# A change to a kernel

A Trainium2 kernel in raw Bass. Each change is traced through the code before it is run; then its result is given, and at the end why.

## The inputs

From the reference program:

~~~python
D_MODEL = 1024
BATCH = 1
SEQ = 256
DEPTH = 2
N_A_LAYERS = DEPTH // 2
N_B_LAYERS = DEPTH - N_A_LAYERS
CHUNK = 128
A_EXPAND = 2
A_WIDTH = A_EXPAND * D_MODEL
A_GROUPS = 16
A_GROUP_DIM = A_WIDTH // A_GROUPS
HEAD_DIM = 64
N_Q_HEADS = D_MODEL // HEAD_DIM
N_KV_HEADS = max(1, N_Q_HEADS // 8)
Q_PER_KV = N_Q_HEADS // N_KV_HEADS
B_WIDTH = N_Q_HEADS * HEAD_DIM
KV_WIDTH = N_KV_HEADS * HEAD_DIM
WINDOW = 128
ROPE_THETA = 10000.0
EPS = 1e-5
DEPTH_2 = 1
N_HEADS_NA = 8
N_HEADS_DIL = 8
D_NA = N_HEADS_NA * HEAD_DIM
D_DIL = N_HEADS_DIL * HEAD_DIM
D_MIX = D_NA + D_DIL
GRID_W = 64
NA_ROWS_MAX = 8
NA_COLS = 16
DIL_CONFIGS = ((128, 1), (512, 4), (2048, 16))
Q_BLOCK = 128
PEER_HEADS = 8
PEER_NKEYS = 128
PEER_N = PEER_NKEYS * PEER_NKEYS
PEER_DKEY = 256
PEER_TOPK = 16
PEER_TOKEN_BLOCK = 128
EPS_2 = 1e-6
_drawn_inputs = setup_inputs
def setup_inputs(seed=0):
    out = dict(first_inputs(seed))
    for name, value in second_inputs(seed + 1).items():
        if name != "x":
            out[name + "_2"] = value
    return out
def setup_inputs(seed=0):
    import zlib
    import numpy as np
    out = dict(_drawn_inputs(seed))
    spreads = {}
    factors = {'a_norm_g': 2.884,
     'a_ln_g': 7.664,
     'a_ln_b': 7.675,
     'a_bs': 3.901,
     'kv_norm_g': 5.844,
     'b_kv': 2.689,
     'b_norm_g': 5.599,
     'b_bq': 6.683,
     'b_sinks': 2.951,
     'norm1_g_2': 3.843,
     'na_rpb_2': 2.723,
     'out_norm_na_g_2': 60.495,
     'out_norm_dil_g_2': 57.524,
     'final_g_2': 22.632,
     'norm2_g_2': 15.012}
    for name, (base, spread) in spreads.items():
        noise = np.random.default_rng([zlib.crc32(name.encode()), seed]).standard_normal(out[name].shape)
        drawn = base * np.exp(spread * noise) if base else spread * noise
        out[name] = __import__('jax').numpy.asarray(drawn.astype(out[name].dtype))
    for name, factor in factors.items():
        out[name] = (out[name] * factor).astype(out[name].dtype)
    return out
~~~

## The kernel

This version passes the check below. Parts that the changes do not touch are left out, as marked.

~~~python
from contextlib import ExitStack
import numpy as np
import concourse.bass as bass
from concourse import mybir
# ... lines 5 to 10 stand in the diff
P = 128
T = 256
NT = T // P
D = 1024
KC = D // P
# ... lines 16 to 18 left out
HD = 64
NPAIR = 8
NMOD = 6 * D // P
NK = 128
PH = 8
TOPK = 16
NEG = -1e30
EPS_A = 1e-5
EPS_B = 1e-6
RING = 4
# ... lines 29 to 37 left out
TOP = 20
EARLY = TOP + T // 8
C_U = C_WQ + 2 * PH
C_V1 = C_U + EARLY
C_UV = C_V1 + EARLY
LATE = NK - EARLY
# ... lines 44 to 49 left out
ROWS = [TOPK // (a + 1) for a in range(TOPK)]
STARTS = [sum(ROWS[:a]) for a in range(TOPK)]
NCAND = sum(ROWS)
class Chain:
    def __init__(self, eng, sem):
        self.eng, self.sem, self.n = eng, sem, 0
    def mark(self, ins):
        self.n += 1
        ins.then_inc(self.sem, 1)
        return self.n
    def after(self, n):
        self.eng.wait_ge(self.sem, n)
    def __call__(self, ins):
        self.after(self.mark(ins))
def up(c, g=None, per=1):
    return c if g is None else g * per + c
# ... lines 66 to 76 left out
def two_block_kernel(nc, stream, xT, vecs, cI, cB, rows, wsT, adaT, att_bias, skT, spill, out):
    with ExitStack() as ctx:
        def sb(name, shape, dt=F32):
            return ctx.enter_context(nc.sbuf_tensor(name, shape, dt))
        def sem(name):
            return ctx.enter_context(nc.semaphore(name))
        raw = sb("raw", [P, RING, CW])
        WH = sb("WH", [P, RING, CW], F32R)
        WL = sb("WL", [P, RING, CW], F32R)
# ... lines 86 to 88 left out
        ident, iota = idio[:, 0:P], idio[:, P:2 * P]
# ... lines 90 to 92 left out
        tmp = [sb(f"tmp{i}", [P, T]) for i in range(6)]
# ... lines 94 to 96 left out
        hot_more = sb("hot_more", [P, 6 * NK])
        base = nc.sbuf_base
        A = sb("A", [P, NK, T])
        assert nc.lookup_mloc(A).addr == base and nc.lookup_mloc(wvH).addr == base_wv
# ... lines 101 to 107 stand in the diff
            assert off + int(np.prod(shape[1:])) * 4 <= T * NK * 4, name
            return nc.alloc_sbuf_tensor_at(name, shape, dt, offset=base + off)
        x = at("x", 0, [P, KC, T])
        uR = at("uR", 8, [P, 2, T])
# ... lines 112 to 127 left out
        R = at("R", 120.5, [P, 2, T])
# ... lines 129 to 144 left out
        t3 = at("t3", 96, [P, 2, T])
        gr2 = at("gr2", 98, [P, 2, T])
        th = at("th", 100, [P, 2, T])
        F = at("F", 68, [P, KC, T])
# ... lines 149 to 174 stand in the diff
        fgr = at("fgr", 12, [P, D])
        yo = at("yo", 16, [P, NT, D])
        sqf = at("sqf", 24, [P, NT, D])
        modT, mod = small[:, 0:NMOD], small[:, NMOD:2 * NMOD]
# ... lines 179 to 181 left out
        small_es = small[:, 128:136].rearrange("p (a k) -> p a k", a=2)
        small_den = small[:, 136:144].rearrange("p (a k) -> p a k", a=2)
        small_rc = small[:, 144:152].rearrange("p (a k) -> p a k", a=2)
        mv = small[:, 152:156]
# ... lines 186 to 191 stand in the diff
        ada_in = [sem(f"ada_in{i}") for i in range(2)]
        bias_in = [sem(f"bias_in{i}") for i in range(2)]
        ada_used = sem("ada_used")
        dve_link, act_link = sem("dve_link"), sem("act_link")
        sum_ready, psn_ready, m_ready, root_ready, r_ready = (
            sem("sum_ready"), sem("psn_ready"), sem("m_ready"), sem("root_ready"), sem("r_ready"))
        rt_ready, rtok_ready = sem("rt_ready"), sem("rtok_ready")
        ones_ready, cb_ready = sem("ones_ready"), sem("cb_ready")
        sq_ready, sacc_done, x_ready = sem("sq_ready"), sem("sacc_done"), sem("x_ready")
        xg_ready, xh_ready, xl_ready = sem("xg_ready"), sem("xh_ready"), sem("xl_ready")
        yf_ready, yh_ready, yl_ready = sem("yf_ready"), sem("yh_ready"), sem("yl_ready")
        v_out, st_done = sem("v_out"), sem("st_done")
        ln_m, ln_root, xhat_ready = sem("ln_m"), sem("ln_root"), sem("xhat_ready")
        ws_ready, vs_ready, sv_mm = sem("ws_ready"), sem("vs_ready"), sem("sv_mm")
        ur_ready, th_ready = sem("ur_ready"), sem("th_ready")
        gr_ready, sg_ready, svb_ready = sem("gr_ready"), sem("sg_ready"), sem("svb_ready")
        k_ready, v_ready = sem("k_ready"), sem("v_ready")
        qb_ready, rope_mm, rope_s, rope_c, q_ready = (
            sem("qb_ready"), sem("rope_mm"), sem("rope_s"), sem("rope_c"), sem("q_ready"))
        s_mm, s_ready, mx_ready, negm_ready, dsk_ready = (
            sem("s_mm"), sem("s_ready"), sem("mx_ready"), sem("negm_ready"), sem("dsk_ready"))
        p_ready, es_ready, den_ready, rc_ready = sem("p_ready"), sem("es_ready"), sem("den_ready"), sem("rc_ready")
        pt_mm, pt_ready, o_mm, on_ready, ot_mm, ot_done = (
            sem("pt_mm"), sem("pt_ready"), sem("o_mm"), sem("on_ready"), sem("ot_mm"), sem("ot_done"))
        gate_ready = sem("gate_ready")
        qt_ready, sc_mm, sc_ready, sc_used = sem("qt_ready"), sem("sc_mm"), sem("sc_ready"), sem("sc_used")
        tr_mm, spill_done = sem("tr_mm"), sem("spill_done")
# ... lines 219 to 225 stand in the diff
            sem("gelu_ready"), sem("w_ready"), sem("wh_ready"), sem("wl_ready"))
        fin_in, fy_ready, fsum_ready, out_ready, out_done = (
            sem("fin_in"), sem("fy_ready"), sem("fsum_ready"), sem("out_ready"), sem("out_done"))
        ada_sum, ln_r, t_ready, mxs_ready, mt_ready = (
            sem("ada_sum"), sem("ln_r"), sem("t_ready"), sem("mxs_ready"), sem("mt_ready"))
        vg_ready, mg_ready, acc_clear, diag_ready = (
            sem("vg_ready"), sem("mg_ready"), sem("acc_clear"), sem("diag_ready"))
        block = ctx.enter_context(nc.Block())
        @block.sync
        def _(sp):
# ... lines 236 to 245 left out
            def row(lo, n):
                return rows[lo:lo + n].partition_broadcast(P)
# ... lines 248 to 252 left out
            sp.dma_start(cb[:, :], row(0, D)).then_inc(c_in, 16)
# ... lines 254 to 256 left out
            later = ([(ws[:, :, :], wsT, a_in)], [(lng[:, :, :].rearrange("p g n -> p (g n)"), row(D, AW), a_in)],
                     [(lnb[:, :, :].rearrange("p g n -> p (g n)"), row(D + AW, AW), a_in)],
                     [(bsb[:, :, :].rearrange("p g n -> p (g n)"), row(D + 2 * AW, AW), a_in)],
                     [(cBt[:, :], cB, b_in), (bvb[:, :], row(D + 3 * AW, P), b_in),
                      (sinkb[:, :, :].rearrange("p m k -> p (m k)"), row(D + 3 * AW + P, 32), b_in)])
            for k, loads in enumerate(later):
                for j in range(RING):
                    load(RING * (k + 1) + j)
                    if j == 1:
                        for dst, src, done in loads:
                            sp.dma_start(dst, src).then_inc(done, 16)
# ... lines 268 to 279 left out
            sp.dma_start(fgr[:, :], row(D + 3 * AW + P + 32, D)).then_inc(fin_in, 16)
# ... lines 281 to 283 left out
            sp.wait_ge(out_done, 16 * NT)
        def fours(eng, n, step):
            for j in range(4):
                step(j)
# ... lines 288 to 296 stand in the diff
            return 4 + 2 * (e % 2)
        ROUNDS = T // 8
        @block.scalar
        def _(act):
            link = Chain(act, act_link)
            ada_pairs = adaT.rearrange("(g j) p n -> j p g n", j=2)
            bias_pairs = att_bias.rearrange("(g j) p n -> j p g n", j=2)
            def load_ada(n, g=None):
                act.wait_ge(ada_used, up(n - 1, g, 2))
                src = adaT[n:n + 1].rearrange("a p n -> p a n") if g is None else ada_pairs[n % 2][:, bass.ds(g + n // 2, 1), :]
                act.dma_start(ada[:, n % 2:n % 2 + 1, :], src).then_inc(ada_in[n % 2], 16)
            def load_bias(m, g=None):
                act.wait_ge(s_ready, up(8 + m - 1, g, 2))
                src = att_bias[m:m + 1].rearrange("a p n -> p a n") if g is None else bias_pairs[m % 2][:, bass.ds(g + m // 2, 1), :]
                act.dma_start(bias[:, m % 2:m % 2 + 1, :], src).then_inc(bias_in[m % 2], 16)
            def hi(c, g=None):
# ... lines 313 to 316 left out
                act.activation(WH[:, slot, :], raw[:, slot, :], ACT.Copy).then_inc(h_done, 1)
# ... lines 318 to 322 left out
            for kc in range(KC):
                act.wait_ge(xg_ready, kc + 1)
                act.activation(X1H[:, kc, :], xg0[:, kc, :], ACT.Copy).then_inc(xh_ready, 1)
# ... lines 326 to 330 left out
            def v_step(q, g=None):
# ... lines 332 to 335 left out
                for t in range(NT):
                    act.activation(tiles(V[:, t, :].rearrange("p (q n) -> p q n", n=T), q, g, 2),
                                   ps[:, q % 2 * 2 + t:q % 2 * 2 + t + 1, 0:T], ACT.Copy,
# ... lines 339 to 352 left out
            def y_high(n, g=None):
                act.wait_ge(yf_ready, up(n + 1, g, 2))
                act.activation(tiles(YH, n, g, 2), tmp[4 + n % 2][:, :].unsqueeze(1), ACT.Copy).then_inc(yh_ready, 1)
# ... lines 356 to 460 left out
            def x1_high(n0):
                for kc in range(KC):
                    act.wait_ge(xg_ready, n0 + kc + 1)
                    act.activation(X1H[:, kc, :], F[:, kc, :], ACT.Copy).then_inc(xh_ready, 1)
# ... lines 465 to 469 left out
            def v2_step(q, g):
                hi(C_V2 + 2 * q + 3, g)
                act.wait_ge(chunk_done, up(C_V2 + 2 * q + 2, g, 4))
                for t in range(NT):
                    act.activation(tiles(vC[:, t, :].rearrange("p (q n) -> p q n", n=T), q, g, 2),
                                   ps[:, q % 2 * 2 + t:q % 2 * 2 + t + 1, 0:T], ACT.Copy).then_inc(v_out, 1)
# ... lines 476 to 479 left out
            def mix_step(m, g=None):
                if m < 8:
# ... lines 482 to 484 left out
                    act.activation(qs[:, m % 2, :], ps[:, m % 2, 0:T], ACT.Copy).then_inc(qt_ready, 1)
# ... lines 486 to 497 left out
            def norm_high(k):
                for n in range(4 * k, 4 * k + 4):
                    act.wait_ge(yf_ready, AG + 8 + n + 1)
                    act.activation(YH[:, n, :], FY[:, n, :], ACT.Copy).then_inc(yh_ready, 1)
# ... lines 502 to 522 left out
            for i in range(4):
                link(act.activation(xtok[:, i // 2, i % 2 * 512:i % 2 * 512 + 512], ps[:, 4 + i, :], ACT.Copy))
            act.dma_start(spill[:, 0:NT * D], xtok[:, :, :].rearrange("p t n -> p (t n)")).then_inc(spill_done, 16)
            act.wait_ge(tr_mm, 2)
            for i in range(2):
                link(act.activation(g2b[:, i * 512:i * 512 + 512], ps[:, 2 + i, :], ACT.Copy))
            act.dma_start(spill[:, NT * D:NT * D + D], g2b[:, :]).then_inc(spill_done, 16)
            def qt_out(n, g=None):
                act.wait_ge(chunk_done, up(C_WQ + 1 + n, g, 4))
                if g is not None or n >= 2:
                    act.wait_ge(sc_mm, up(n - 1, g, 4))
                act.activation(qt[:, n % 2, :], ps[:, n % 2, 0:T], ACT.Copy).then_inc(qt_ready, 1)
# ... lines 535 to 541 stand in the diff
                hi(C_WQ + 3 + n, g)
                qt_out(n, g)
                if g is not None or n >= 1:
                    sc_out(n - 1, g)
            for n in range(4):
# ... lines 547 to 550 left out
            def early_step(j, g=None):
                hi(C_U + 3 + j, g)
                act.wait_ge(chunk_done, up(C_U + j + 1, g, 4))
                act.activation(tiles(A, j, g, 4), ps[:, j % 2:j % 2 + 1, 0:T], ACT.Gelu).then_inc(gelu_ready, 1)
                if g is None and j == 0:
                    sc_out(2 * PH - 1)
            fours(act, TOP, early_step)
# ... lines 558 to 574 stand in the diff
            def gelu_round(m):
                j, n = TOP + m, min(T, 8 * (m + 2))
# ... lines 577 to 583 stand in the diff
            hot_second(0)
            for e in range(ROUNDS):
# ... lines 586 to 594 stand in the diff
            def early_down(j, g=None):
                if g is not None or j >= 2:
                    act.wait_ge(chunk_done, up(C_V1 + j - 1, g, 4))
                act.activation(wvH[:, j % 2:j % 2 + 1, :], tiles(A, j, g, 4), ACT.Copy).then_inc(wh_ready, 1)
                hi(C_V1 + 3 + j, g)
            fours(act, EARLY, early_down)
            def gelu(i, g=None):
# ... lines 602 to 604 left out
                act.activation(tmp[i % 2][:, :], ps[:, i % 2, 0:T], ACT.Gelu).then_inc(gelu_ready, 1)
            def w_high(i, g=None):
                act.wait_ge(w_ready, up(i + 1, g, 2))
                act.wait_ge(chunk_done, up(C_UV + 2 * i - 1, g, 4))
                act.activation(wvH[:, i % 2, :], tmp[2 + i % 2][:, :], ACT.Copy).then_inc(wh_ready, 1)
# ... lines 610 to 634 left out
        def _(dve):
            link = Chain(dve, dve_link)
            def lo(c, g=None):
# ... lines 638 to 641 left out
                dve.tensor_tensor(WL[:, slot, :], raw[:, slot, :], WH[:, slot, :].bitcast(F32),
                                  ALU.subtract).then_inc(l_done, 1)
            def ada_tile(n, g=None):
# ... lines 645 to 647 left out
                dve.tensor_tensor_reduce(ada[:, n % 2, :], ada[:, n % 2, :], cb[:, :], 1.0, 0.0,
                                         ALU.mult, ALU.add, st2).then_inc(ada_sum, 1)
                dve.wait_ge(ada_sum, up(n + 1, g, 2))
                dve.tensor_copy(column(modT, n, g, 2), st2).then_inc(ada_used, 1)
            def newton(y, m, t, last):
                link(dve.tensor_tensor(t, y, y, ALU.mult))
                link(dve.tensor_tensor(t, t, m, ALU.mult))
                link(dve.tensor_scalar(t, t, -0.5, 1.5, ALU.mult, ALU.add))
                dve.tensor_tensor(y, y, t, ALU.mult).then_inc(last, 1)
            def rms(k, width, eps, sums):
                dve.wait_ge(psn_ready, k + 1)
                dve.tensor_scalar(nm[:, :], sums, 1.0 / width, eps, ALU.mult, ALU.add).then_inc(m_ready, 1)
# ... lines 660 to 790 left out
            def soft_in(p, g, sinks):
# ... lines 792 to 801 left out
                ins = dve.scalar_tensor_tensor(out=s[:, :, :].rearrange("p (h t) k -> p h (t k)", h=2),
# ... lines 803 to 893 left out
            def modulated(k, gains, shifts):
# ... lines 895 to 899 left out
                for kc in range(KC):
                    dve.wait_ge(mt_ready, k * KC + kc + 1)
                    dve.tensor_scalar(F[:, kc, :], F[:, kc, :], shifts[:, kc:kc + 1], None, ALU.add).then_inc(xg_ready, 1)
                for kc in range(KC):
                    dve.wait_ge(xh_ready, (3 + k) * KC + kc + 1)
                    dve.tensor_tensor(X1L[:, kc, :], F[:, kc, :], X1H[:, kc, :].bitcast(F32),
                                      ALU.subtract).then_inc(xl_ready, 1)
# ... lines 907 to 936 left out
            link(dve.tensor_tensor(mod[:, 32:48], modT[:, 32:48], vec[:, V_ADAB + 32:V_ADAB + 48], ALU.add))
            link(dve.tensor_scalar(s2, mod[:, 32:40], 1.0, None, ALU.add))
# ... lines 939 to 952 left out
            def cout_step(n, g):
                lo(C_COUT + 3 + n, g)
                dve.wait_ge(chunk_done, up(C_COUT + n + 1, g, 4))
                dve.scalar_tensor_tensor(out=tiles(x, n, g, 4), in0=ps[:, n % 2:n % 2 + 1, 0:T],
                                         scalar=column(mod[:, 16:24], n, g, 4), in1=tiles(x, n, g, 4),
                                         op0=ALU.mult, op1=ALU.add).then_inc(x_ready, 1)
            with dve.Fori(0, 2) as g:
                for n in range(4):
                    cout_step(n, g)
            dve.wait_ge(bias_in[0], (NPAIR // 2 + 1) * 16)
            dve.tensor_tensor(diags[:, :, :], ident.unsqueeze(1).broadcast_to([P, KC, P]),
# ... lines 964 to 998 stand in the diff
                    vb, ib = vb.broadcast_to([P, R16, b - a]), ib.broadcast_to([P, R16, b - a])
                link.mark(dve.tensor_tensor(cand[:, :, at0:at0 + w], va, vb, ALU.add))
                link.mark(dve.scalar_tensor_tensor(out=cid[:, :, at0:at0 + w], in0=ia, scalar=float(NK), in1=ib,
                                                   op0=ALU.mult, op1=ALU.add))
            link.after(link.n)
# ... lines 1004 to 1033 stand in the diff
                gates = ps[:, gate_bank(e):gate_bank(e) + 2, :].rearrange("p b (t n) -> p (b t) n", t=4)
                done = A[:, 0:in_place(e), 8 * e:8 * e + 8].rearrange("p j t -> p t j")
                dve.tensor_tensor(done, done, gates[:, :, 0:in_place(e)], ALU.mult).then_inc(gm_ready, 1)
            def product_round(m):
# ... lines 1038 to 1056 stand in the diff
            product_round(ROUNDS - 2)
            product_round(ROUNDS - 1)
            dve.wait_ge(gm_ready, ROUNDS)
            dve.wait_ge(prod_ready, ROUNDS)
            dve.wait_ge(l_done, C_V1 + 3)
            def early_down(j, g=None):
# ... lines 1063 to 1065 left out
                dve.tensor_tensor(wvL[:, j % 2:j % 2 + 1, :], tiles(A, j, g, 4),
                                  wvH[:, j % 2:j % 2 + 1, :].bitcast(F32), ALU.subtract).then_inc(wl_ready, 1)
                lo(C_V1 + 3 + j, g)
            fours(dve, EARLY, early_down)
            def gated(i, g=None):
# ... lines 1071 to 1073 left out
                dve.tensor_tensor(tmp[2 + i % 2][:, :].unsqueeze(1), tmp[i % 2][:, :].unsqueeze(1),
                                  tiles(A, EARLY + i, g, 2), ALU.mult).then_inc(w_ready, 1)
            def w_low(i, g=None):
                dve.wait_ge(wh_ready, up(EARLY + i + 1, g, 2))
                dve.wait_ge(chunk_done, up(C_UV + 2 * i - 1, g, 4))
                dve.tensor_tensor(wvL[:, i % 2, :], tmp[2 + i % 2][:, :], wvH[:, i % 2, :].bitcast(F32),
                                  ALU.subtract).then_inc(wl_ready, 1)
# ... lines 1081 to 1101 left out
            for t in range(NT):
# ... lines 1103 to 1105 left out
                dve.tensor_tensor(yo[:, t, :], yo[:, t, :], xt2[:, t, :], ALU.add).then_inc(fy_ready, 1)
            dve.wait_ge(fsum_ready, NT)
            dve.tensor_scalar(st0, fsum, 1.0 / D, EPS_B, ALU.mult, ALU.add).then_inc(ln_m, 1)
# ... lines 1109 to 1116 left out
        def _(pool):
# ... lines 1118 to 1122 left out
            def v_affine(n, g=None):
                if g is not None or n >= 2:
                    pool.wait_ge(sv_mm, up(n - 1, g, 2))
                src = Vg[:, n] if g is None else \
# ... lines 1127 to 1158 left out
            def add_square(k, acc, g=None):
# ... lines 1160 to 1162 left out
                pool.tensor_tensor(acc, acc, tmp[4][:, :], ALU.add).then_inc(sacc_done, 1)
# ... lines 1164 to 1166 left out
            def rope(i, dst, waits, g=None):
# ... lines 1168 to 1174 left out
                pool.tensor_tensor(dst, t3[:, k, :], tmp[2 + k][:, :], ALU.add).then_inc(q_ready, 1)
# ... lines 1176 to 1187 left out
            with pool.Fori(0, KC) as g:
                for k, (acc, square) in enumerate(((tmp[5], tmp[4]), (tmp[2], tmp[3]))):
                    pool.wait_ge(sq_ready, up(8 + k + 2, g, 2))
                    pool.wait_ge(sacc_done, up(8 + k, g, 2))
                    pool.tensor_tensor(acc[:, :], acc[:, :], square[:, :], ALU.add).then_inc(sacc_done, 1)
# ... lines 1193 to 1203 left out
            pool.wait_ge(l_done, C_WQ + 3)
            def pool_low(c, g=None):
                slot = c % RING
                pool.wait_ge(h_done, up(c + 1, g, RING))
# ... lines 1208 to 1224 stand in the diff
            pe.wait_ge(c_in, 32)
            def product(out_ap, stat, mov, k0=0, first=True, last=True):
                sH, sL, mH, mL = (*stat, *mov)
                for kc in range(KC):
                    for i, (a, b) in enumerate(((sH, mH), (sH, mL), (sL, mH))):
                        mm = pe.matmul(out_ap, a(kc), b(kc), start=(first and kc == 0 and i == 0),
                                       stop=(last and kc == KC - 1 and i == 2))
                return mm
# ... lines 1233 to 1238 left out
            def feature_tile(c, g, bank, XH, XL, k0=0, first=True, last=True):
                pe.wait_ge(l_done, up(c + 1, g, RING))
                mm = product(ps[:, bank, 0:T], (weight(WH, c % RING), weight(WL, c % RING)),
                             (acts(XH, k0), acts(XL, k0)), first=first, last=last)
                mm.then_inc(chunk_done, 1)
            def token_tiles(c, g, bank, XH, XL, n):
                pe.wait_ge(l_done, up(c + n, g, RING))
                for t in range(NT):
# ... lines 1247 to 1251 left out
                    mm = product(o, (x_tile(XH), x_tile(XL)),
                                 (weight(WH, c % RING, n), weight(WL, c % RING, n)))
                mm.then_inc(chunk_done, n)
# ... lines 1255 to 1257 left out
            def turn_rms(k):
                pe.wait_ge(r_ready, k + 1)
                for t in range(NT):
                    mm = pe.transpose(ps[:, 7, T + t * P:T + (t + 1) * P], R[:, k % 2, t * P:(t + 1) * P], ident)
                mm.then_inc(rt_ready, 1)
# ... lines 1263 to 1273 left out
            def ug_step(n, g=None):
# ... lines 1275 to 1286 left out
                for c in range(NT):
                    mm = pe.matmul(ps[:, 4 + n % 2, c * P:(c + 1) * P], vs[:, n % 2, c * P:(c + 1) * P],
                                   w.rearrange("p a t -> p (a t)"), start=True, stop=True)
                mm.then_inc(sv_mm, 1)
# ... lines 1291 to 1317 left out
            def scores(p, g, kslot):
                for h in range(2):
                    hs = slice(h * HD, (h + 1) * HD)
                    for t in range(NT):
                        mm = pe.matmul(ps[:, 4 + h, t * T:(t + 1) * T], qs[hs, p % 2, t * P:(t + 1) * P],
                                       ks[hs, kslot, :], start=True, stop=True)
                mm.then_inc(s_mm, 1)
            def turn_probs(p, g):
# ... lines 1326 to 1328 left out
                for h in range(2):
                    for kt in range(NT):
                        for t in range(NT):
                            k = kt * NT + t
                            mm = pe.transpose(ps[:, 6 + h, k * P:(k + 1) * P],
                                              pr[:, 2 * h + t, kt * P:(kt + 1) * P], ident)
                mm.then_inc(pt_mm, 1)
            def values(p, g, v_of):
                pe.wait_ge(pt_ready, up(2 * p + 2, g, 4))
                for t in range(NT):
                    for h in range(2):
                        for kt in range(NT):
                            mm = pe.matmul(ps[:, 2 + (p + 1) % 2, T + t * P + h * HD:T + t * P + (h + 1) * HD],
# ... lines 1342 to 1344 left out
            def turn_out(p, g):
                pe.wait_ge(on_ready, up(p + 1, g, 2))
                for t in range(NT):
                    mm = pe.transpose(ps[:, 2 + (p + 1) % 2, T + t * P:T + (t + 1) * P], on[:, t, :], ident)
# ... lines 1349 to 1435 left out
            for t in range(NT):
                for kc in range(KC):
                    mm = pe.transpose(ps[:, 4 + 2 * t + kc // 4, kc % 4 * P:(kc % 4 + 1) * P],
                                      x[:, kc, t * P:(t + 1) * P], ident)
            mm.then_inc(tr_mm, 1)
            pe.wait_ge(diag_ready, 1)
            for i in range(2):
                mm = pe.matmul(ps[:, 2 + i, :], ones[:, :],
                               diags[:, 4 * i:4 * i + 4, :].rearrange("p k n -> p (k n)"), start=True, stop=True)
            mm.then_inc(tr_mm, 1)
            pe.wait_ge(xl_ready, 5 * KC)
            pe.wait_ge(sk_in, 16)
            def key_scores(n, g=None):
# ... lines 1449 to 1451 left out
                for t in range(NT):
                    mm = pe.matmul(ps[:, 2 + n % 2, t * P:(t + 1) * P], qt[:, n % 2, t * P:(t + 1) * P],
                                   sk[:, n % 2, :], start=True, stop=True)
                mm.then_inc(sc_mm, 1)
# ... lines 1456 to 1467 left out
            def early_up(j, g=None):
                if g is not None or j >= 2:
                    pe.wait_ge(gelu_ready, up(j - 1, g, 4))
                else:
                    pe.wait_ge(qt_ready, 8 + 2 * PH - 1 + j)
                feature_tile(C_U + j, g, j % 2, X1H, X1L)
                if g is None and j == 0:
# ... lines 1475 to 1486 stand in the diff
                    pe.wait_ge(gate_out, e - 1)
                for n in range(8):
# ... lines 1489 to 1498 stand in the diff
                pe.wait_ge(l_done, up(c + 1, g, RING))
                pe.wait_ge(wl_ready, up(j + 1, g, per))
                slot = c % RING
                for t in range(NT):
                    ts_ = slice(t * P, (t + 1) * P)
                    for h in range(2):
                        hs = slice(h * 512, (h + 1) * 512)
                        for i, (a, b) in enumerate(((wvH, WH), (wvH, WL), (wvL, WH))):
                            mm = pe.matmul(ps[:, 4 + 2 * t + h, :], a[:, j % 2, ts_], b[:, slot, hs],
                                           start=(first and i == 0), stop=(last and i == 2),
                                           skip_group_check=True)
                mm.then_inc(chunk_done, 1)
# ... lines 1511 to 1514 left out
            pe.wait_ge(gm_ready, ROUNDS)
            pe.wait_ge(gate_out, ROUNDS)
# ... lines 1517 to 1525 left out
            down(NK - 1, NCHUNK - 1, last=True)
def _constants():
    ident = np.eye(P, dtype=np.float32)
    iota = np.tile(np.arange(P, dtype=np.float32), (P, 1))
    half = HD // 2
    perm = np.zeros((P, P), np.float32)
    for f in range(P):
        if f % HD < half:
            perm[f + half, f] = -1.0
        else:
            perm[f - half, f] = 1.0
    inv = np.float32(10000.0) ** (-np.arange(0, HD, 2, dtype=np.float32) / np.float32(HD))
    ang = np.arange(T, dtype=np.float32)[:, None] * inv[None, :]
    f = np.arange(P) % half
    cosT, sinT = np.cos(ang).astype(np.float32).T[f], np.sin(ang).astype(np.float32).T[f]
    q, k = np.arange(T)[:, None], np.arange(T)[None, :]
    window = np.where((k <= q) & (k > q - 128), 0.0, NEG).astype(np.float32)
# ... lines 1543 to 1548 left out
    logc = np.where(count > 0, np.log(np.maximum(count, 1)), NEG)
    dil = (-slopes[:, None, None] * d[None] + logc[None]).astype(np.float32)
    return np.concatenate([ident, iota], 1), np.concatenate([perm, cosT, sinT, mask], 1), dil
# ... lines 1552 to 1561 left out
def kernel(**inputs):
# ... lines 1563 to 1592 left out
    rows = np.concatenate([a["c_2"][0], a["a_ln_g"][0], a["a_ln_b"][0], a["a_bs"][0].reshape(-1), a["b_kv"][P:],
# ... lines 1594 to 1616 left out
~~~

## The check

Each version is built for the chip and then run in the instruction-level simulator with its race detector on. The run must end, and the outputs must be finite and agree with the reference within bounds. A version can fail by a data race, a semaphore race, a deadlock, NaN or inf, wrong values, a read of memory that it has not written, or a refusal by the build. The simulator fills memory that was never written with NaN and refuses most reads of bytes that still belong to an earlier tile. The race detector takes semaphore waits and drains, with what follows from them, as order. Queue order serves between TensorE's matmuls and transposes, except in the row-tile case below; on another engine it does not order a compute instruction's write after an earlier compute instruction's read, whatever the distance. It also counts as data races, when nothing orders them, two engines on one PSUM bank and 32-partition quadrant, reads included; two matmuls from different row tiles of one tiling mode into one bank and quadrant; and two Pool instructions in which different Q7 cores both read or both write the same 16 partitions, the cores being counted from each operand's start partition. A wait on an engine's compute instruction covers its earlier compute instructions. Most reads of SBUF or PSUM bytes last written under another tensor's name are refused, padding included.

## Change 1, to the kernel above

~~~diff
--- before.py
+++ after.py
@@ -5,6 +5,7 @@
 F32 = mybir.dt.float32
 F32R = mybir.dt.float32r
 U32 = mybir.dt.uint32
+I32 = mybir.dt.int32
 ALU = mybir.AluOpType
 ACT = mybir.ActivationFunctionType
 AX_X = mybir.AxisListType.X
@@ -101,7 +102,8 @@
         base_hot = nc.lookup_mloc(tmp[3]).addr
         O1 = nc.alloc_sbuf_tensor_at("O1", [P, 8, NK], F32, offset=base_hot)
         O2a = nc.alloc_sbuf_tensor_at("O2a", [P, 4, NK], F32, offset=base_hot + 8 * NK * 4)
-        O2b = nc.alloc_sbuf_tensor_at("O2b", [P, 2, 4, NK], F32, offset=base_hot + 12 * NK * 4)
+        O2b = nc.alloc_sbuf_tensor_at("O2b", [P, 4, NK], F32, offset=base_hot + 12 * NK * 4)
+        gelu2 = nc.alloc_sbuf_tensor_at("gelu2", [P, 2, T], F32, offset=base_hot + 16 * NK * 4)
         assert base_hot + 20 * NK * 4 <= base
         def at(name, kib, shape, dt=F32):
             off = int(kib * 1024)
@@ -149,26 +151,22 @@
         FY = at("FY", 76, [P, KC, T])
         bias = at("bias", 100, [P, 2, 4 * T])
         vC = at("vC", 108, [P, NT, D])
-        eq = at("eq", TOP, [P, NT * PH, TOPK, NCAND])
+        below = at("below", TOP, [P, NT * PH, TOPK, NCAND], I32)
         qt = at("qt", 68, [P, 2, T])
         sc = at("sc", 70, [P, 2, NT, NK])
         v16 = at("v16", 72, [P, NT, 2 * PH, TOPK])
-        i16 = at("i16", 74, [P, NT, 2 * PH, TOPK])
+        i16 = at("i16", 74, [P, NT, 2 * PH, TOPK], U32)
         cand = at("cand", 76, [P, NT * PH, NCAND])
         cid = at("cid", 79.5, [P, NT * PH, NCAND])
         best = at("best", 83, [P, NT * PH, TOPK])
         pos = at("pos", 84, [P, NT * PH, TOPK], U32)
-        posf = at("posf", 85, [P, NT * PH, TOPK])
-        sid = at("sid", 86, [P, NT * PH, TOPK])
         i1 = at("i1", 87, [P, NT * PH, TOPK])
         i2 = at("i2", 88, [P, NT * PH, TOPK])
         sk = at("sk", 99, [P, 2, NK])
         sc2 = at("sc2", 90, [P, NT, NK])
-        ix8 = at("ix8", 91, [P, NT, TOPK], U32)
         g2b = at("g2b", 92, [P, D])
         diags = at("diags", 100, [P, KC, P])
         zsum = at("zsum", 91.5, [P, NT * PH])
-        posi = at("posi", 104, [P, NT * PH, TOPK], U32)
         xtok = at("xtok", 108, [P, NT, D])
         xt2 = at("xt2", 0, [P, NT, D])
         g2r = at("g2r", 8, [P, D])
@@ -186,6 +184,12 @@
         rstd, st0, st1 = small[:, 156:158], small[:, 158:160], small[:, 160:162]
         st2, fsum = small[:, 162:163], small[:, 164:166]
         ps = ctx.enter_context(nc.psum_tensor("ps", [P, 8, 512], F32))
+        gate_l, i1_l, i2_l = ps[:, 2, 0:T], ps[:, 2, T:2 * T], ps[:, 3, 0:T]
+        v_second = ps[:, 4, 0:T].rearrange("p (r k) -> p r k", k=TOPK)
+        i_second = ps[:, 4, T:2 * T].rearrange("p (r k) -> p r k", k=TOPK)
+        place_key = ps[:, 5, 0:T].rearrange("p (r k) -> p r k", k=TOPK)
+        first_u = ps[:, 6, 0:T].bitcast(U32).rearrange("p (r k) -> p r k", k=TOPK)
+        second_u = ps[:, 6, T:2 * T].bitcast(U32).rearrange("p (r k) -> p r k", k=TOPK)
         raw_in = [sem(f"raw_in{i}") for i in range(RING)]
         h_done, l_done, chunk_done = sem("h_done"), sem("l_done"), sem("chunk_done")
         x_in, c_in, a_in, b_in, sk_in = sem("x_in"), sem("c_in"), sem("a_in"), sem("b_in"), sem("sk_in")
@@ -219,7 +223,7 @@
         lists_ready, lt_mm, lt_ready, exp_in, exp_ready = (
             sem("lists_ready"), sem("lt_mm"), sem("lt_ready"), sem("exp_in"), sem("exp_ready"))
         hot2_ready = [sem(f"hot2_ready{i}") for i in range(2)]
-        gm_ready, prod_ready = sem("gm_ready"), sem("prod_ready")
+        gm_ready, prod_ready, eq_ready = sem("gm_ready"), sem("prod_ready"), sem("eq_ready")
         dist_ready, dist2_ready = sem("dist_ready"), sem("dist2_ready")
         hot_ready, gate_mm, gate_out = sem("hot_ready"), sem("gate_mm"), sem("gate_out")
         gelu_ready, w_ready, wh_ready, wl_ready = (
@@ -288,9 +292,9 @@
             with eng.Fori(1, n // 4) as g:
                 for j in range(4):
                     step(j, g)
-        def hot2_in(e, half):
-            i2s = tmp[2][:, 8 * e + 4 * half:8 * e + 4 * half + 4]
-            return iota.unsqueeze(1).broadcast_to([P, 4, NK]), i2s.unsqueeze(2).broadcast_to([P, 4, NK])
+        iota4 = iota.unsqueeze(1).broadcast_to([P, 4, NK])
+        def of_four(row, e, half):
+            return row[:, 8 * e + 4 * half:8 * e + 4 * half + 4].unsqueeze(2).broadcast_to([P, 4, NK])
         def in_place(e):
             return TOP + max(0, e - 1)
         def gate_bank(e):
@@ -535,7 +539,7 @@
             def sc_out(n, g=None):
                 act.wait_ge(sc_mm, up(n + 1, g, 4))
                 if g is not None or n >= 2:
-                    act.wait_ge(sc_used, up(n - 1, g, 4))
+                    act.wait_ge(sc_used, up(2 * n - 2, g, 8))
                 act.activation(sc[:, n % 2, :, :].rearrange("p t n -> p (t n)"), ps[:, 2 + n % 2, 0:T],
                                ACT.Copy).then_inc(sc_ready, 1)
             def wq_step(n, g=None):
@@ -558,17 +562,16 @@
             act.wait_ge(exp_in, 1)
             act.activation(best[:, :, :], best[:, :, :], ACT.Exp).then_inc(exp_ready, 1)
             act.wait_ge(lt_mm, 1)
-            for i in range(3):
-                act.activation(tmp[i][:, :], ps[:, 4 + i, 0:T], ACT.Copy).then_inc(lt_ready, 1)
+            act.activation(tmp[2][:, :], i2_l, ACT.Copy).then_inc(lt_ready, 1)
             act.wait_ge(spill_done, 32)
             def hot_second(e):
-                o = O2b[:, e % 2, :, :].rearrange("p k n -> p (k n)")
+                o = O2b[:, :, :].rearrange("p k n -> p (k n)")
                 act.wait_ge(dist_ready, e + 1)
                 act.activation(o, o, ACT.Square).then_inc(dist2_ready, 1)
                 act.wait_ge(dist2_ready, e + 1)
                 act.activation(o, o, ACT.Relu, bias=ones[:, 0:1], scale=-1.0).then_inc(hot2_ready[1], 1)
             def gates_out(e):
-                act.wait_ge(gate_mm, 8 * e + 8)
+                act.wait_ge(gate_mm, 2 * e + 2)
                 src = ps[:, gate_bank(e):gate_bank(e) + 2, :].rearrange("p b (t n) -> p (b t) n", t=4)
                 act.activation(A[:, in_place(e):NK, 8 * e:8 * e + 8].rearrange("p j t -> p t j"),
                                src[:, :, in_place(e):NK], ACT.Copy).then_inc(gate_out, 1)
@@ -577,7 +580,7 @@
                 act.wait_ge(chunk_done, C_U + j + 1)
                 if m >= 2:
                     act.wait_ge(prod_ready, m - 1)
-                ins = act.activation(ps[:, 2 + j % 2, 0:n], ps[:, j % 2, 0:n], ACT.Gelu)
+                ins = act.activation(gelu2[:, m % 2, 0:n], ps[:, j % 2, 0:n], ACT.Gelu)
                 if n < T:
                     ins = act.activation(A[:, j, n:T], ps[:, j % 2, n:T], ACT.Gelu)
                 ins.then_inc(gelu_ready, 1)
@@ -586,9 +589,9 @@
                 if e >= 1:
                     gelu_round(e - 1)
                 hi(C_U + TOP + 3 + e)
+                gates_out(e)
                 if e + 1 < ROUNDS:
                     hot_second(e + 1)
-                gates_out(e)
             gelu_round(ROUNDS - 1)
             act.wait_ge(gm_ready, ROUNDS)
             act.wait_ge(prod_ready, ROUNDS)
@@ -964,35 +967,36 @@
                               mod[:, 40:48].unsqueeze(2).broadcast_to([P, KC, P]), ALU.mult).then_inc(diag_ready, 1)
             rms(6, D, EPS_B, ps[:, 7, 0:T])
             modulated(1, s2, mod[:, 24:32])
-            def top16(rows, firsts, bests, places):
+            def top16(rows, firsts, bests, places, taken):
                 a = [link.mark(dve.max(b[:, 0:8], row)) for row, b in zip(rows, bests)]
                 for row, b, place, first in zip(rows, bests, places, a):
                     link.after(first)
                     link.mark(dve.max_index(place[:, 0:8], b[:, 0:8], row))
-                c = [link.mark(dve.match_replace(rest, b[:, 0:8], row, NEG)) for row, rest, b in zip(rows, firsts, bests)]
+                c = [taken.mark(dve.match_replace(rest, b[:, 0:8], row, NEG)) for row, rest, b in zip(rows, firsts, bests)]
                 d = []
                 for rest, b, replaced in zip(firsts, bests, c):
-                    link.after(replaced)
+                    taken.after(replaced)
                     d.append(link.mark(dve.max(b[:, 8:16], rest)))
                 for rest, b, place, second in zip(firsts, bests, places, d):
                     link.after(second)
                     last = link.mark(dve.max_index(place[:, 8:16], b[:, 8:16], rest))
                 return last
+            used = Chain(dve, sc_used)
             for n in range(2 * PH):
                 dve.wait_ge(sc_ready, n + 1)
                 last = top16([sc[:, n % 2, t, :] for t in range(NT)], [sc2[:, t, :] for t in range(NT)],
-                             [v16[:, t, n, :] for t in range(NT)], [ix8[:, t, :] for t in range(NT)])
-                link.after(last)
-                dve.tensor_copy(i16[:, :, n, :], ix8[:, :, :]).then_inc(sc_used, 1)
-            dve.wait_ge(sc_used, 2 * PH)
+                             [v16[:, t, n, :] for t in range(NT)], [i16[:, t, n, :] for t in range(NT)], used)
+            link.after(last)
             vr = v16[:, :, :, :].rearrange("p t (h q) k -> p (t h) q k", q=2)
             ir = i16[:, :, :, :].rearrange("p t (h q) k -> p (t h) q k", q=2)
+            R16 = NT * PH
+            link.mark(dve.tensor_copy(v_second, vr[:, :, 1, :]))
+            link(dve.tensor_copy(i_second, ir[:, :, 1, :]))
             steps_ = [(a, a + 1, ROWS[a], STARTS[a]) for a in range(8)] + [(8, TOPK, 1, STARTS[8])]
-            R16 = NT * PH
             for a, b, n, at0 in steps_:
                 w = n * (b - a)
                 va, ia = vr[:, :, 0, a:b], ir[:, :, 0, a:b]
-                vb, ib = vr[:, :, 1, 0:n], ir[:, :, 1, 0:n]
+                vb, ib = v_second[:, :, 0:n], i_second[:, :, 0:n]
                 if n > 1:
                     va, ia = va.broadcast_to([P, R16, n]), ia.broadcast_to([P, R16, n])
                 elif b - a > 1:
@@ -1004,30 +1008,27 @@
             for r in range(1, R16, 2):
                 rs = (r - 1, r)
                 last = top16([cand[:, k, :] for k in rs], [sc2[:, k % 2, 0:NCAND] for k in rs],
-                             [best[:, k, :] for k in rs], [pos[:, k, :] for k in rs])
+                             [best[:, k, :] for k in rs], [pos[:, k, :] for k in rs], link)
             link.after(last)
             link(dve.tensor_copy(zsum[:, :], best[:, :, 0]))
             dve.tensor_tensor(best[:, :, :], best[:, :, :], zsum[:, :].unsqueeze(2).broadcast_to([P, R16, TOPK]),
                               ALU.subtract).then_inc(exp_in, 1)
-            link(dve.tensor_copy(posf[:, :, :], pos[:, :, :]))
-            link(dve.tensor_tensor(eq[:, :, :, :].rearrange("p r k c -> p (r k) c"),
-                                   posf[:, :, :].rearrange("p r k -> p (r k)").unsqueeze(2)
-                                   .broadcast_to([P, R16 * TOPK, NCAND]),
-                                   iota[:, 0:NCAND].unsqueeze(1).broadcast_to([P, R16 * TOPK, NCAND]), ALU.is_equal))
-            link(dve.tensor_tensor(eq[:, :, :, :], eq[:, :, :, :],
-                                   cid[:, :, :].unsqueeze(2).broadcast_to([P, R16, TOPK, NCAND]), ALU.mult))
-            link(dve.tensor_reduce(sid[:, :, :], eq[:, :, :, :], AX_X, ALU.add))
-            link(dve.tensor_copy(pos[:, :, :], sid[:, :, :]))
-            link(dve.tensor_scalar(posi[:, :, :], pos[:, :, :], 7, None, ALU.logical_shift_right))
-            link(dve.tensor_scalar(pos[:, :, :], pos[:, :, :], NK - 1, None, ALU.bitwise_and))
-            link(dve.tensor_copy(i1[:, :, :], posi[:, :, :]))
-            link(dve.tensor_copy(i2[:, :, :], pos[:, :, :]))
+            link.mark(dve.tensor_scalar(place_key, pos[:, :, :], float(NK * NK), None, ALU.mult))
+            link(dve.scalar_tensor_tensor(out=cid[:, :, :], in0=iota[:, 0:NCAND].unsqueeze(1).broadcast_to([P, R16, NCAND]),
+                                          scalar=float(NK * NK), in1=cid[:, :, :], op0=ALU.mult, op1=ALU.add))
+            link(dve.tensor_tensor(below[:, :, :, :], cid[:, :, :].unsqueeze(2).broadcast_to([P, R16, TOPK, NCAND]),
+                                   place_key.unsqueeze(3).broadcast_to([P, R16, TOPK, NCAND]), ALU.subtract))
+            link(dve.tensor_reduce(pos[:, :, :], below[:, :, :, :].bitcast(U32), AX_X, ALU.min))
+            link.mark(dve.tensor_scalar(first_u, pos[:, :, :], 7, None, ALU.logical_shift_right))
+            link(dve.tensor_scalar(second_u, pos[:, :, :], NK - 1, None, ALU.bitwise_and))
+            link.mark(dve.tensor_copy(i1[:, :, :], first_u))
+            link(dve.tensor_copy(i2[:, :, :], second_u))
             dve.wait_ge(exp_ready, 1)
             link(dve.tensor_reduce(zsum[:, :], best[:, :, :], AX_X, ALU.add))
             link(dve.reciprocal(zsum[:, :], zsum[:, :]))
             dve.tensor_tensor(best[:, :, :], best[:, :, :], zsum[:, :].unsqueeze(2).broadcast_to([P, R16, TOPK]),
                               ALU.mult).then_inc(lists_ready, 1)
-            dve.wait_ge(lt_ready, 3)
+            dve.wait_ge(lt_mm, 1)
             def gated_round(e):
                 dve.wait_ge(gate_out, e + 1)
                 dve.wait_ge(gelu_ready, in_place(e))
@@ -1038,19 +1039,24 @@
                 j, n = TOP + m, min(T, 8 * (m + 2))
                 dve.wait_ge(gelu_ready, j + 1)
                 dve.wait_ge(gate_out, min(ROUNDS, m + 2))
-                dve.tensor_tensor(A[:, j, 0:n], A[:, j, 0:n], ps[:, 2 + j % 2, 0:n], ALU.mult).then_inc(prod_ready, 1)
+                dve.tensor_tensor(A[:, j, 0:n], A[:, j, 0:n], gelu2[:, m % 2, 0:n], ALU.mult).then_inc(prod_ready, 1)
+            def hot_first(e, half):
+                if e >= 1:
+                    dve.wait_ge(gate_mm, 2 * e - 1 + half)
+                dve.tensor_tensor(O1[:, 4 * half:4 * half + 4, :], iota4, of_four(i1_l, e, half),
+                                  ALU.is_equal).then_inc(eq_ready, 1)
+            def hot_gated(e, half):
+                o = O1[:, 4 * half:4 * half + 4, :]
+                dve.wait_ge(eq_ready, 2 * e + half + 1)
+                dve.tensor_tensor(o, o, of_four(gate_l, e, half), ALU.mult).then_inc(hot_ready, 1)
             for e in range(ROUNDS):
-                if e >= 1:
-                    dve.wait_ge(gate_mm, 8 * e - 4)
-                dve.tensor_tensor(O2a[:, :, :], *hot2_in(e, 0), ALU.is_equal).then_inc(hot2_ready[0], 1)
-                for n in range(8):
-                    if e >= 1:
-                        dve.wait_ge(gate_mm, 8 * e + n - 7)
-                    t = 8 * e + n
-                    dve.tensor_scalar(O1[:, n, :], iota, tmp[1][:, t:t + 1], tmp[0][:, t:t + 1],
-                                      ALU.is_equal, ALU.mult).then_inc(hot_ready, 1)
+                hot_first(e, 0)
+                dve.tensor_tensor(O2a[:, :, :], iota4, of_four(i2_l, e, 0), ALU.is_equal).then_inc(hot2_ready[0], 1)
+                hot_gated(e, 0)
+                hot_first(e, 1)
                 if e >= 1:
                     gated_round(e - 1)
+                hot_gated(e, 1)
                 if e >= 2:
                     product_round(e - 2)
             gated_round(ROUNDS - 1)
@@ -1208,17 +1214,14 @@
                 pool.tensor_tensor(WL[:, slot, :], raw[:, slot, :], WH[:, slot, :].bitcast(F32),
                                    ALU.subtract).then_inc(l_done, 1)
             fours(pool, 2 * PH + TOP, lambda n, g=None: pool_low(C_WQ + 3 + n, g))
-            pool.wait_ge(lt_ready, 3)
+            pool.wait_ge(lt_ready, 1)
             def distance(e):
-                if e >= 2:
-                    pool.wait_ge(gate_mm, 8 * e - 8)
-                pool.tensor_tensor(O2b[:, e % 2, :, :], *hot2_in(e, 1), ALU.subtract).then_inc(dist_ready, 1)
-            distance(0)
-            distance(1)
+                if e >= 1:
+                    pool.wait_ge(gate_mm, 2 * e)
+                pool.tensor_tensor(O2b[:, :, :], iota4, of_four(tmp[2], e, 1), ALU.subtract).then_inc(dist_ready, 1)
             for e in range(ROUNDS):
+                distance(e)
                 pool_low(C_U + TOP + 3 + e)
-                if e + 2 < ROUNDS:
-                    distance(e + 2)
         @block.tensor
         def _(pe):
             pe.wait_ge(ones_ready, 1)
@@ -1475,12 +1478,11 @@
                     key_scores(2 * PH - 1)
             fours(pe, TOP, early_up)
             pe.wait_ge(lists_ready, 1)
-            for i, src in enumerate((best, i1, i2)):
+            for row, src in ((gate_l, best), (i1_l, i1), (i2_l, i2)):
                 for t in range(NT):
-                    mm = pe.transpose(ps[:, 4 + i, t * P:(t + 1) * P],
+                    mm = pe.transpose(row[:, t * P:(t + 1) * P],
                                       src[:, t * PH:(t + 1) * PH, :].rearrange("p h k -> p (h k)"), ident)
             mm.then_inc(lt_mm, 1)
-            pe.wait_ge(lt_ready, 3)
             for e in range(ROUNDS):
                 if e >= 2:
                     pe.wait_ge(gm_ready, e - 1)
@@ -1489,10 +1491,11 @@
                     half, k = n // 4, n % 4
                     if k == 0:
                         pe.wait_ge(hot2_ready[half], e + 1)
-                    pe.wait_ge(hot_ready, 8 * e + n + 1)
-                    moving = O2a[:, k, :] if half == 0 else O2b[:, e % 2, k, :]
-                    pe.matmul(ps[:, gate_bank(e) + half, k * P:(k + 1) * P], O1[:, n, :], moving,
-                              start=True, stop=True).then_inc(gate_mm, 1)
+                        pe.wait_ge(hot_ready, 2 * e + half + 1)
+                    mm = pe.matmul(ps[:, gate_bank(e) + half, k * P:(k + 1) * P], O1[:, n, :],
+                                   (O2a, O2b)[half][:, k, :], start=True, stop=True)
+                    if k == 3:
+                        mm.then_inc(gate_mm, 1)
                 pe.wait_ge(gelu_ready, TOP + e - 1)
                 feature_tile(C_U + TOP + e, None, (TOP + e) % 2, X1H, X1L)
             def down(j, c, g=None, per=2, first=False, last=False):
~~~

### Trace

1. The hunks, in order.
- `I32` is added.
- `O2b` becomes one slot [P, 4, NK]; `gelu2` [P, 2, T] takes bytes 8192 to 10240 past `base_hot`.
- `eq` becomes `below` (I32); `i16` becomes U32; `posf`, `sid`, `ix8`, `posi` go.
- New PSUM views: `gate_l`, `i1_l` in bank 2, `i2_l` in bank 3, `v_second`, `i_second` in bank 4, `place_key` in bank 5, `first_u`, `second_u` in bank 6.
- New semaphore `eq_ready`; helpers `iota4`, `of_four`.
- `sc_out` waits for `sc_used` at `2 * n - 2`.
- ScalarE copies only `i2_l` to `tmp[2]`; `gates_out` waits for `gate_mm` at `2 * e + 2`.
- `gelu_round` writes `gelu2`; `gates_out(e)` moves before `hot_second(e + 1)`.
- `top16` marks `match_replace` on `taken`; second halves are copied to bank 4.
- Ids are recovered by a subtraction and a min; VectorE waits for `lt_mm` instead of `lt_ready` 3.
- VectorE rounds use `hot_first`, `hot_gated` and read banks 2 and 3.
- Pool waits for `lt_ready` 1 and runs `distance(e)` each round.
- List transposes go to banks 2 and 3; the TensorE wait on `lt_ready` goes; `gate_mm` counts twice a round.

2. Space. `O1` 4096, `O2a` 2048, `O2b` 2048 and `gelu2` 2048 bytes sum to 10240 = `20 * NK * 4`, the asserted bound. NCAND = 16+8+5+4+3+2+2+2+8 = 50, so `below` is 16·16·50·4 = 51200 bytes, KiB 20 to 70. It overlaps `qt` (68 to 70), whose last reader, `key_scores(15)`, precedes `sc_ready` 16, which VectorE waits for.

3. Is `sc` overwritten early? Tile n raises `sc_used` to 2n+1 and 2n+2. `sc_out(2)` waits for 2, the second `match_replace` of tile 0; `sc_out(7)` waits for 12 (tile 5); `sc_out(15)` waits for 28 (tile 13). In the loop the stride is 8 per four tiles. The `match_replace` is the last reader of `row`, and a wait on it covers the earlier `max_index`. The counts fit.

4. With `link.after(last)` gone from the loop, can tile n+1's `match_replace` overwrite `sc2` under tile n's last `max_index`? Tile n+1 runs `link.after(first)` on its own `max` beforehand, and that covers every earlier VectorE instruction. `i16` is read after the `link.after(last)` that follows the loop.

5. Banks 4, 5, 6 under VectorE. Their last printed readers are the `xtok` copies of `ps[:, 4 + i, :]`, which precede `sc_out` on ScalarE, so `dve.wait_ge(sc_ready, n + 1)` covers them. TensorE meanwhile uses banks 0, 1 (`early_up`) and 2, 3 (`key_scores`), and writes banks 4 to 7 again only after `pe.wait_ge(lists_ready, 1)`. `link(dve.tensor_copy(i_second, ...))` orders both copies before the candidate loop.

6. Operand legality. The Trainium skill's page "PSUM — Partial Sum Buffer" allows VectorE 4-byte writes to PSUM and at most one tensor input from PSUM. `place_key`, `first_u`, `second_u` are 4-byte. Each new two-input instruction pairs one PSUM view with an SBUF operand. Pool reads `iota4` and `tmp[2]`, both SBUF.

7. Values of the new selection. `cid` becomes c·16384 + id, at most 50·16384 = 819200, exact in fp32. `below` is (c − pos)·16384 + id. For c < pos it is negative, and as U32 lies near 2^32; for c = pos it is the id, below 16384; for c > pos it is at least 16384. The min is the id. `pos` is rewritten after two `link(...)` waits that cover its read by the `place_key` multiply. Shift by 7 and mask 127 give `i1`, `i2`.

8. Transposes into banks 2 and 3. The last ScalarE read of these banks is `sc_out(15)`, bank 3; `sc_ready` 16, then `lists_ready`, orders it before the TensorE writes. `lt_mm` rises on the last transpose, and both readers wait for it.

9. Who reads bank 3 after `lt_mm`? ScalarE: `act.wait_ge(lt_mm, 1)`, then `act.activation(tmp[2][:, :], i2_l, ACT.Copy).then_inc(lt_ready, 1)`, with `i2_l = ps[:, 3, 0:T]` on all 128 partitions. VectorE: `dve.wait_ge(lt_mm, 1)`, then round 0. `hot_first(0, 0)` has no wait because `e >= 1` is false, and reads bank 2. The next instruction is `dve.tensor_tensor(O2a[:, :, :], iota4, of_four(i2_l, e, 0), ALU.is_equal)`, columns 0 to 3 of bank 3, all four quadrants.

10. Does any wait order these two reads? The removed line `dve.wait_ge(lt_ready, 3)` was VectorE's only printed tie to the copy before round 0; `lt_ready` is now waited for by Pool alone. The last VectorE wait on ScalarE is `exp_ready` 1, raised by the Exp that precedes the copy. In the other direction, ScalarE's waits before the copy are `exp_in` and `lt_mm`, both raised before VectorE's round 0. Both stretches are printed in full in the diff. The same skill page states that a ScalarE read and a VectorE read of one bank and quadrant collide, and the check counts that pair as a data race. The two reads of bank 3 are unordered.

11. Round 1 repeats it. `hot_first(1, 0)` waits for `gate_mm` 1, which rests on `hot2_ready[0]` and `hot_ready` 1, both from VectorE. The first tie to the copy is `gate_mm` 2, through `lt_ready`, `dist_ready` and `hot2_ready[1]`, taken in `hot_first(1, 1)` after the second `O2a` read. From round 2 on the reads are ordered.

12. One-hot buffers. `gate_mm` reaches 2e+1 after half 0 and 2e+2 after half 1. `hot_first(1, 0)` waits for 1 and `hot_first(1, 1)` for 2; at e = 31 they are 61 and 62. The `O2a` write follows the half-0 wait. `distance(1)` waits for 2, `distance(31)` for 62, when round e−1 has finished with `O2b`. `hot_gated` waits for `eq_ready` 2e+half+1, its own compare; TensorE waits for the same count of `hot_ready`. `gates_out(31)` waits for 64, the total.

13. `gelu2`. `gelu_round(m)` writes slot m % 2, columns 0:n; `product_round(m)` reads the same range after `gelu_ready` j+1. Reuse waits for `prod_ready` m−1, the product of round m−2, which held that slot.

14. A cycle from the reordering? ScalarE round e: `hi`, `gates_out(e)`, `hot_second(e + 1)`. `distance(e + 1)` follows `pool_low(C_U + TOP + 3 + e)`, which needs the `hi` already issued, and `gate_mm` 2e+2. `gated_round(e - 1)` before `hot_gated(e, 1)` needs `gate_out` e and a gelu of round e−3, both independent of round e. `feature_tile(C_U + TOP + e)` needs the low part from three rounds back. The first waits of `hi` are left out. The printed waits form no cycle.

15. Weighing. Operands, counts, values and slot reuse close on printed lines. The one open fault is step 10: ScalarE's copy of `i2_l` and VectorE's round-0 compare both read PSUM bank 3, released by the same `lt_mm` increment with no wait between them. The missing order holds on every schedule, and it is met at the start of the gate rounds. The forecast is a data race by PSUM bank conflict.

Verdict before the run: it fails with a data race (chance of passing: 6 in 100).

### Result

The version failed with a data race.

~~~text
PsumBankConflict: PSUM bank conflict (core 0): Activation READ(ps) and the earlier DVE READ(ps) both use PSUM bank 3, partitions 0-31, and nothing orders them: the earlier instruction is DVE instruction #1014 and engine Activation is only synchronized with DVE instructions through #1012.
Prior Instruction I-4365 : DVE TensorTensor out=[dt.float32@O2a_50_set:[[512, 128], [1, 512]]] in=[dt.float32@idio_set+128:[[256, 128], [0, 4], [1, 128]], dt.float32@ps_set+1536:[[4096, 128], [1, 4], [0, 128]]] op=AluOpType.is_equal  update:S[hot2_ready0]++1
Current Instruction I-1567 : ACT Activation wait:S[lt_mm]>=1 out=[dt.float32@tmp2_set:[[256, 128], [1, 256]]] in=[dt.float32@ps_set+1536:[[4096, 128], [1, 256]], 0, 1, 0] func=ActivationFunctionType.Copy  update:S[lt_ready]++1
~~~

## Trying a fix

Step 10 found this fault: the message's DVE instruction #1014 is round 0's `O2a` compare reading `i2_l`, the Activation READ is the copy into `tmp[2]`, and synchronization through #1012 falls short of it. Making VectorE wait for `lt_ready` 1 also covers step 11's second read.

~~~diff
--- before.py
+++ after.py
@@ -1029,5 +1029,5 @@
             dve.tensor_tensor(best[:, :, :], best[:, :, :], zsum[:, :].unsqueeze(2).broadcast_to([P, R16, TOPK]),
                               ALU.mult).then_inc(lists_ready, 1)
-            dve.wait_ge(lt_mm, 1)
+            dve.wait_ge(lt_ready, 1)
             def gated_round(e):
                 dve.wait_ge(gate_out, e + 1)
~~~

The copy raises `lt_ready` after its own `lt_mm` wait, so one VectorE wait orders bank 2 and bank 3 reads after both the transposes and the copy. The copy needs nothing from the gate rounds, so no cycle arises, and one increment supplies the count for Pool and VectorE. Space is unchanged. The remaining risk is a later fault that the early stop hid, in the gate rounds or the selected values; the printed counts and ranges agree, so a pass is likely. Chance of passing: 88 in 100.

The patched version passed the check.

The run confirms that the one replaced line closes the reported pair and that nothing further stopped the check; the patched version was not run on a chip. The patch cures the fault and keeps the rest of the change. It gives up one overlap: `hot_first(0, 0)`, which reads bank 2, now waits for the copy too. Keeping the `lt_mm` wait and adding the `lt_ready` wait between `hot_first(0, 0)` and round 0's `O2a` compare would leave that overlap.

## Why change 1 failed

The deciding rule is stated by the check and by the Trainium skill's page "PSUM — Partial Sum Buffer": two engines on one bank and quadrant at once collide, reads against reads included, and the check counts such a pair when nothing orders it. Before the change VectorE read SBUF copies behind `dve.wait_ge(lt_ready, 3)`.

By that page a chip is harmed when the two reads overlap: a collision error is raised and colliding readers mostly get wrong data (not run on a chip).

The trace in hindsight. Steps 9 and 10 decided it. Step 6's "Each new two-input instruction pairs one PSUM view with an SBUF operand" is too broad: the new `scalar_tensor_tensor` into `cid` reads `iota` and `cid`, both SBUF, which leaves its conclusion standing. Step 5 followed only printed readers of banks 4 to 6, and step 14 rested on the left-out waits of `hi` and left `gelu_round(e - 1)`, which runs before `hi`, out of ScalarE's round. The patched version keeps those lines unchanged and passed, which settles them for the simulator, along with the `sc_used` counts, the min selection, the single-slot `O2b` and the `gelu2` reuse.

To carry over. When a change makes one engine access a PSUM bank while another engine still accesses the same bank and 32-partition quadrant, check that waits or drains, directly or through other engines, order the two accesses, two reads included. A shared wait on the producing transpose orders neither reader against the other.
